# A change to a kernel

A Trainium2 kernel in raw Bass. Each change is traced through the code before it is run; then its result is given, and at the end why.

## The inputs

From the reference program:

~~~python
D_MODEL = 1024
BATCH = 1
SEQ = 512
DEPTH = 1
SB_HEADS = 16
SB_HEAD_DIM = 64
SB_WIDTH = SB_HEADS * SB_HEAD_DIM
RET_HEADS = 4
RET_QK_DIM = 256
RET_V_DIM = 2 * RET_QK_DIM
RET_QK_WIDTH = RET_HEADS * RET_QK_DIM
RET_V_WIDTH = RET_HEADS * RET_V_DIM
N_BRANCH = 2
BLOCK = 128
D_FF = -(-8 * D_MODEL // (3 * 256)) * 256
ROPE_BASE = 10000.0
EPS = 1e-6
N_MOD = 6
IN_SPLITS = (SB_WIDTH, 2 * SB_WIDTH, 3 * SB_WIDTH,
             3 * SB_WIDTH + RET_QK_WIDTH,
             3 * SB_WIDTH + 2 * RET_QK_WIDTH,
             3 * SB_WIDTH + 2 * RET_QK_WIDTH + RET_V_WIDTH,
             3 * SB_WIDTH + 2 * RET_QK_WIDTH + 2 * RET_V_WIDTH)
IN_WIDTH = 3 * SB_WIDTH + 2 * RET_QK_WIDTH + 2 * RET_V_WIDTH + N_BRANCH * D_MODEL
MEM_LEN = 256
MIX_WIDTH = D_MODEL
GDN_HEADS = 4
GDN_HEAD_DIM = 128
GDN_WIDTH = GDN_HEADS * GDN_HEAD_DIM
CFM_WIDTH = MIX_WIDTH - GDN_WIDTH
GDN_SHORT_CONV = 4
CHUNK = 64
CFM_KERNEL = 31
XATTN_HEADS = 4
D_FF_2 = 2816
FFN_CONV = 3
def setup_inputs(seed=0):
    out = dict(first_inputs(seed))
    for name, value in second_inputs(seed + 1).items():
        if name != "x":
            out[name + "_2"] = value
    return out
def setup_inputs(seed=0):
    import zlib
    import numpy as np
    out = dict(_drawn_inputs(seed))
    spreads = {}
    factors = {'g_norm1': 3.233,
     'b_branch': 8.0,
     'g_norm2': 3.221,
     'cfm_ln_b_2': 4.643,
     'ffn_conv_b_2': 3.966,
     'cfm_dw_b_2': 2.728}
    for name, (base, spread) in spreads.items():
        noise = np.random.default_rng([zlib.crc32(name.encode()), seed]).standard_normal(out[name].shape)
        drawn = base * np.exp(spread * noise) if base else spread * noise
        out[name] = jnp.asarray(drawn.astype(out[name].dtype))
    for name, factor in factors.items():
        out[name] = (out[name] * factor).astype(out[name].dtype)
    return out
~~~

## The kernel

This version passes the check below. Parts that the changes do not touch are left out, as marked.

~~~python
from contextlib import ExitStack, contextmanager
import numpy as np
import concourse.bass as bass
from concourse import mybir
F32 = mybir.dt.float32
F32R = mybir.dt.float32r
BF16 = mybir.dt.bfloat16
ALU = mybir.AluOpType
ACT = mybir.ActivationFunctionType
AX = mybir.AxisListType
P = 128
D = 1024
KT = D // P
T = 512
NB = T // P
# ... lines 16 to 44 left out
class At:
    def __init__(self, c, i=None, m=0):
        self.c, self.i, self.m = c, i, m
    def __add__(self, k):
        return At(self.c + k, self.i, self.m)
    def val(self):
        return self.c if self.i is None else self.i * self.m + self.c
    def slot(self, n):
        assert self.m % n == 0
        return self.c % n
    def div(self, n):
        assert self.m % n == 0
        return At(self.c // n, self.i, self.m // n)
class Count:
    def __init__(self, eng, sem):
        self.eng, self.sem, self.at = eng, sem, At(0)
    def own(self, ins):
        ins.then_inc(self.sem, 1)
        self.at = self.at + 1
        self.eng.wait_ge(self.sem, self.at.val())
    def next(self, n=1):
        self.at = self.at + n
        self.eng.wait_ge(self.sem, self.at.val())
    def skip(self, n=1):
        self.at = self.at + n
@contextmanager
def loop(eng, n, counts):
    start = [c.at.c for c, _ in counts]
    with eng.Fori(0, n) as i:
        for (c, per), s in zip(counts, start):
            c.at = At(s, i, per)
        yield i
        for (c, per), s in zip(counts, start):
            assert c.at.c == s + per, (str(c.sem), c.at.c - s, per)
    for (c, per), s in zip(counts, start):
        c.at = At(s + n * per)
# ... lines 81 to 85 left out
TILES = [
# ... lines 87 to 104 left out
U0, N_UNITS = starts(PHASES)
T0, _ = starts(TILES)
# ... lines 107 to 129 left out
def build_program(nc, dram):
    ctx = ExitStack()
    with ctx:
# ... lines 133 to 157 left out
        two_sums = fixed("two_sums", (P, KT + 1))
# ... lines 159 to 166 left out
        spare = fixed("spare", (P, T))
        rs_sb = spare[:]
        norm_at = at[0]
        sqacc = fixed("sqacc", (P, T))
        sqt = fixed("sqt", (P, T))
# ... lines 172 to 216 left out
        xt = [sqacc[:], sqt[:], gb[:], xt3[:]]
# ... lines 218 to 223 left out
        def product(m):
            return [sqacc[:], sqt[:], tn[:, 0, :], tn[:, 1, :], late[:, 0, :], late[:, 1, :], late[:, 2, :],
# ... lines 226 to 229 left out
        state = [spare[:], sqacc[:]]
        (memf, mem_hi, mem_lo, yv, kmt, vm, qx, px, pxt, xcols), _ = overlay(
            over, ("memf", (P, KT, MEM), F32), ("mem_hi", (P, KT, MEM), F32R), ("mem_lo", (P, KT, MEM), F32R),
            ("yv", (P, KT, T), F32), ("kmt", (P, KT, MEM), F32), ("vm", (P, 2, D), F32), ("qx", (P, KT, T), F32),
            ("px", (P, 2, NB, MEM), F32), ("pxt", (P, 2, 2 * T), F32), ("xcols", (P, 2, 3, NB), F32))
        (xo_hi, xo_lo, yv_o), _ = overlay(over, ("xo_hi", (P, KT, T), F32R), ("xo_lo", (P, KT, T), F32R),
                                          ("yv_o", (P, KT, T), F32))
        msq = bt[:, :, :].rearrange("p c n -> p (c n)")
        ht2 = sqt
        (g_hi, g_lo), _ = overlay(over, ("g_hi", (P, FT, T), F32R), ("g_lo", (P, FT, T), F32R))
        (yv2,), _ = overlay(x_at, ("yv2", (P, KT, T), F32))
        acc = ctx.enter_context(nc.psum_tensor("acc", [P, 2 * T], F32))
        aux = ctx.enter_context(nc.psum_tensor("aux", [P, 6 * T], F32))
        rs = aux[:, 5 * T:6 * T]
        def bank(t):
            b = t.slot(2)
            return acc[:, b * T:(b + 1) * T]
# ... lines 247 to 252 left out
        hi_ready, lo_ready, unit_used = sem("hi_ready"), sem("lo_ready"), sem("unit_used")
        acc_free = [sem("acc_free0"), sem("acc_free1")]
        S = {n: sem(n) for n in (
            "dve_step", "act_step", "pool_step",
# ... lines 257 to 263 stand in the diff
            "gate_ready", "msb_ready", "qk_rot", "rv_ready", "rsc_done", "rsc_ready", "oraw_ready",
            "oprod_ready", "orh_ready", "or_ready", "merged_f", "merged_hi", "merged",
            "resid_ready", "hidden_f", "hidden_hi", "hidden",
# ... lines 267 to 281 left out
        def _(sp_):
            def load(u):
                s = u.slot(RING)
                if u.i is not None or u.c >= RING:
                    sp_.wait_ge(lo_ready, (u + (1 - RING)).val())
                if u.i is None:
                    src = dram["weights"][u.c]
                else:
                    src = dram["weights"][bass.ds(u.val(), 1), :, :].rearrange("a p n -> (a p) n")
                sp_.dma_start(raw[s][:], src).then_inc(raw_loaded[s], 16)
# ... lines 292 to 310 left out
            with sp_.Fori(0, RET_H) as i:
                for j in range(16):
                    if 6 <= j < 14:
                        n = At(2 * KT + j - 6, i, 8)
                        sp_.wait_ge(S["ada_used"], n.val())
# ... lines 316 to 332 left out
        def _(pool):
            step = Count(pool, S["pool_step"])
            rsq, used = Count(pool, S["rsq_ready"]), Count(pool, S["rsq_used"])
            def add_square(k):
# ... lines 337 to 339 left out
                if k == KT - 1:
                    pool.sem_inc(S["sq_ready"], 1)
# ... lines 342 to 345 left out
            def split_lo(u):
                s = u.slot(RING)
                pool.wait_ge(hi_ready, (u + 1).val())
# ... lines 349 to 373 left out
            pool.sem_inc(S["cf_pool"], 1)
            for j in range(RING):
                split_lo(At(U0["mix_out"] + j))
            split_units(U0["mix_out"] + RING, U0["kv"])
            for j in range(AHEAD):
                split_lo(At(U0["kv"] + j))
            rsq.skip(KT)
            used.skip(KT - 1)
# ... lines 382 to 385 left out
        def _(act):
            step = Count(act, S["act_step"])
            own = {n: Count(act, S[n]) for n in S}
            def f(out, in_, func=ACT.Copy, **kw):
                return nc.scalar.activation(out, in_, func, **kw)
            def split_hi(u):
                if u.i is None and u.c >= NU:
                    return
                s = u.slot(RING)
                act.wait_ge(raw_loaded[s], (u.div(RING).val() + 1) * 16)
                if u.i is not None or u.c >= RING:
                    act.wait_ge(unit_used, (u + (1 - RING)).val())
                f(w_hi[s][:], raw[s][:]).then_inc(hi_ready, 1)
            def root(scale):
                own["stat_ready"].next()
                own["root_ready"].own(f(rcol[:, 0:NB], rs[:, 0:NB], ACT.Sqrt, scale=scale, bias=eps[:, 0:1]))
            def roots(sums, scale, dst, done, small=0):
                step.own(f(sums, sums, ACT.Ln, scale=scale, bias=eps[:, small:small + 1]))
                done.own(f(dst, sums, ACT.Exp, scale=-0.5))
# ... lines 405 to 408 left out
                                         bias=mod[:, shift * KT + k:shift * KT + k + 1]))
            def square_tile(k):
# ... lines 411 to 416 stand in the diff
                if k >= 3:
                    own["rsq_used"].next()
                own["rsq_ready"].own(f(aux[:, (2 + k % 2) * T:(3 + k % 2) * T] if k else sqacc[:], resid[:, k, :], ACT.Square))
                if k == KT - 1:
                    own["rsq_used"].next(2)
# ... lines 422 to 426 left out
            own["rsq_used"].next(2)
# ... lines 428 to 441 left out
            def qk_tile(u, t, dst, scale):
                split_hi(u + AHEAD)
                act.wait_ge(unit_used, (u + 1).val())
                own["qk_hi_ready"].own(f(dst[:], bank(t), scale=scale))
            qk_tile(u, At(0), qt_hi, SC)
            qk_tile(u + 1, At(1), kt_hi, 1.0)
            def pair(p):
# ... lines 449 to 465 left out
                    own["tile_done"].next()
# ... lines 467 to 479 left out
                act.wait_ge(unit_used, (u + 1).val())
                step.own(f(gates[:, p, :], bank(t), ACT.Identity, bias=cols[:, C0["b_branch"] + p:C0["b_branch"] + p + 1]))
                nc.scalar.sem_inc(acc_free[t.slot(2)], 1)
# ... lines 483 to 487 left out
                    own["tile_done"].next()
                    own["osb_hi_ready"].own(f(osb_hi[:, PAIRS - 1, :], bank(At(31))))
                split_hi(At(U0["sb_out"] + n + AHEAD))
            with loop(act, RET_H, [(own["rv_ready"], 4), (own["tile_done"], 8), (own["oraw_ready"], 4),
# ... lines 492 to 496 left out
                act.wait_ge(unit_used, (u0 + 8).val())
                for b in range(NB):
                    own["rv_ready"].own(f(rv[:, b, :], aux[:, (2 + b) * T:(3 + b) * T]))
                def gate(e):
                    split_hi(u0 + 8 + e + AHEAD)
                    act.wait_ge(unit_used, (u0 + 8 + e + 1).val())
                    own["gate_ready"].own(f(gate_t[:, e % 2, :], bank(At(e)), ACT.Silu))
                    nc.scalar.sem_inc(acc_free[e % 2], 1)
# ... lines 505 to 509 left out
                for e in range(RET_VT):
                    own["tile_done"].next()
                    own["oraw_ready"].own(f(oraw[:, e, :], bank(At(e))))
                    nc.scalar.sem_inc(acc_free[e % 2], 1)
# ... lines 514 to 520 left out
                own["tile_done"].skip(4)
                for j in range(4):
                    split_hi(u0 + 12 + j + AHEAD)
            with loop(act, 2, [(own["gate_ready"], 4), (own["merged_f"], 4), (own["merged_hi"], 4)]) as i:
                for n in range(4):
                    u = At(U0["merge"] + n, i, 4)
                    split_hi(u + AHEAD)
                    act.wait_ge(unit_used, (u + 1).val())
                    own["gate_ready"].own(f(gate_t[:, n % 2, :], bank(At(n)), ACT.Sigmoid,
                                            bias=cols[:, bass.ds(i * 4 + (C0["b_branch"] + KT + n), 1)]))
                    nc.scalar.sem_inc(acc_free[n % 2], 1)
# ... lines 532 to 539 left out
            with loop(act, FT // 2, [(own["gate_ready"], 2), (own["hidden_f"], 2), (own["hidden_hi"], 2)]) as i:
                for n in range(2):
                    u, t = At(U0["ff_in"] + 2 * n, i, 4), At(2 * n)
                    split_hi(u + AHEAD)
                    act.wait_ge(unit_used, (u + 1).val())
                    own["gate_ready"].own(f(gate_t[:, n, :], bank(t), ACT.Silu))
                    nc.scalar.sem_inc(acc_free[t.slot(2)], 1)
# ... lines 547 to 560 left out
            f(sqt[:], resid[:, KT - 1, :], ACT.Square).then_inc(S["sq_ready"], 1)
# ... lines 562 to 567 left out
            def free(t):
                nc.scalar.sem_inc(acc_free[t.slot(2)], 1)
# ... lines 570 to 693 left out
            for k in range(CFM_T):
                own["cfc_ready"].next()
                own["cfsq_ready"].own(f(cfin[:, k, 0:T], cfy[:, k, :], ACT.Square))
# ... lines 697 to 699 left out
            own["stat_ready"].next()
            roots(bank(At(T0["mix_out"] + 1)), 1.0 / (CFM_T * P), bank(At(T0["mix_out"] + 1)), own["rs_ready"])
# ... lines 702 to 714 left out
            own["memsq_ready"].own(f(msq, flat(memf[:, :, :]), ACT.Square))
            own["memstat_done"].next()
            roots(aux[:, 4 * T:4 * T + MEM], 1.0 / D, aux[:, 4 * T:4 * T + MEM], own["memroot_ready"])
            for n in range(1, 5):
                split_hi(At(U0["mix_out"] + n + AHEAD))
            own["memn_ready"].next()
# ... lines 721 to 726 stand in the diff
                split_hi(u + AHEAD)
                act.wait_ge(unit_used, (u + 1).val())
                own["km_ready"].own(f(kmt[:, n, :], bank(t)[:, 0:MEM]))
                free(t)
# ... lines 731 to 753 left out
            def values_hi(h):
                for d in range(2):
                    own["tile_done"].next()
                    own["xo_hi_ready"].own(f(xo_hi[:, 2 * h + d, :], bank(At(T0["xq"] + V_AT[2 * h + d]))))
            own["tile_done"].skip(6)
# ... lines 759 to 770 left out
            split_hi(At(U0["xo"] + AHEAD))
            values_hi(1)
            turned(2)
            exps(3)
            values_hi(2)
            turned(3)
# ... lines 777 to 782 stand in the diff
                own["res_ready"].next()
                own["norm_hi"].own(f(x_hi[:, k, :], resid[:, k, :], scale=norm_g[4][:, k:k + 1]))
                own["rsq_ready"].own(f(yv_o[:, k, :], resid[:, k, :], ACT.Square))
# ... lines 786 to 790 left out
            def first_tap(m, src, n):
# ... lines 792 to 794 left out
                own["conv0_ready"].own(f(tn[:, m, :], src, ACT.Identity, scale=w, bias=b))
# ... lines 796 to 798 left out
            def hidden_half(n):
                own["conv2_ready"].next()
                own["hidden_f"].next()
                own["hidden_hi"].own(f(at_tile(g_hi, n), ht2[:]))
            def at_tile(buf, k):
                return buf[:, bass.ds(k, 1), :].rearrange("p a n -> p (a n)")
# ... lines 805 to 815 left out
            with loop(act, FT // 2 - 2, [(own["scaled"], 4), (own["conv0_ready"], 4), (own["conv2_ready"], 4),
                                         (own["silu2_ready"], 2), (own["hidden_f"], 2), (own["hidden_hi"], 2)]) as i:
                for n in range(2):
                    for m in range(2):
                        split_hi(At(U0["up"] + 12 + 2 * n + m, i, 4))
                        first_tap(m, up_bank(8 + 2 * n + m), i * 4 + (8 + 2 * n + m))
                    gate_half()
# ... lines 823 to 828 stand in the diff
            own = {n: Count(dve, S[n]) for n in S}
            step = own["dve_step"]
            V = nc.vector
            def col(name, k):
                return cols[:, bass.ds(k + C0[name], 1)]
            def free(t):
                V.sem_inc(acc_free[t.slot(2)], 1)
            def at_tile(buf, k):
                return buf[:, bass.ds(k, 1), :].rearrange("p a n -> p (a n)")
            def take_rs():
                own["rs_ready"].next()
                step.own(V.tensor_copy(rs_sb, rs))
            def evict(dst, t, end=None):
                (end or step).own(V.tensor_tensor(dst, bank(t), rs_sb, ALU.mult))
                free(t)
            dve.wait_ge(S["consts_loaded"], 48)
            sm = {n: small[:, SM0[n]:SM0[n] + P] for n, _ in SMALL}
            ready = own["consts_ready"]
            step.own(V.memset(eps[:, 0:1], EPS))
            ready.own(V.memset(eps[:, 1:2], EPS * EPS))
            ready.own(V.tensor_copy(negtri_r[:], sm["neg_tri"]))
            ready.own(V.tensor_scalar(negone_r[:], sm["ones"], -1.0, None, ALU.mult))
            ready.own(V.tensor_copy(ident_b[:], sm["ident"]))
            ready.own(V.tensor_scalar(mask_b[:], sm["keep"], -NEG, NEG, ALU.mult, ALU.add))
            ready.own(V.tensor_scalar(causal_b[:], sm["tri"], -NEG, NEG, ALU.mult, ALU.add))
            def ada(w, dst, k):
                c = c_act[:, k:k + 1]
                if k == 0:
                    return V.tensor_scalar(dst[:], w, c, None, ALU.mult)
                return V.scalar_tensor_tensor(dst[:], w, c, dst[:], ALU.mult, ALU.add)
            def invert():
                own["root_ready"].next()
                own["recip_ready"].own(V.reciprocal(rcol[:, 0:NB], rcol[:, 0:NB]))
# ... lines 862 to 944 left out
            def rotate(u, dst):
                a, b = bank(At(0)), bank(At(1))
                dve.wait_ge(unit_used, (u + 1).val())
# ... lines 948 to 950 left out
                dve.wait_ge(unit_used, (u + 2).val())
# ... lines 952 to 964 left out
            own["tile_done"].skip(PAIRS)
            own["sq_ready"].skip(1)
            with loop(dve, RET_H, [(own["recip_ready"], 1), (own["rs_ready"], 1), (step, 10 + 3 + 6 + 1 + 1 + 16), (own["qk_rot"], 2), (own["ada_used"], 8), (own["ada1_loaded"], 16 * KT),
# ... lines 968 to 982 left out
                V.sem_inc(S["decay_free"], 1)
                own["decay_free"].skip()
# ... lines 985 to 996 left out
                step.own(V.tensor_tensor(mod[:, bass.ds(i * KT + 2 * KT, KT)], aux[:, 4 * T:4 * T + KT],
                                         cols[:, bass.ds(i * KT + (C0["b_ada"] + 2 * KT), KT)], ALU.add))
                own["tile_done"].skip(RET_VT)
                take_rs()
                for n in range(KT):
                    if n % 2 == 0:
                        own["tile_done"].next()
                    else:
                        dve.wait_ge(unit_used, (u0 + 12 + n // 2 + 1).val())
                    evict(sqt[:], At(n))
                    step.own(V.tensor_tensor(pret[:, n, :], pret[:, n, :], sqt[:], ALU.add))
            step.own(V.scalar_tensor_tensor(gain2[:], mod[:, 4 * KT:5 * KT], 1.0,
                                            cols[:, C0["g_norm2"]:C0["g_norm2"] + KT], ALU.add, ALU.mult))
            with loop(dve, 2, [(step, 4), (own["gate_ready"], 4), (own["merged_f"], 4), (own["merged_hi"], 4),
                               (own["merged"], 4)]) as i:
                for n in range(4):
                    own["gate_ready"].next()
                    m = mt[:, n % 2, :]
                    step.own(V.tensor_tensor(m, gate_t[:, n % 2, :], at_tile(pret, i * 4 + n), ALU.mult))
                    own["merged_f"].own(V.tensor_tensor(m, m, at_tile(msb, i * 4 + n), ALU.add))
# ... lines 1017 to 1028 stand in the diff
                    dve.wait_ge(unit_used, At(U0["out"] + n + 1, i, 4).val())
                    residual(At(n), i * 4 + n, 2)
            V.sem_inc(S["sq_ready"], 1)
            own["sq_ready"].skip()
            invert()
            norm(gain2, mod[:, 3 * KT:4 * KT])
            with loop(dve, FT // 2, [(own["gate_ready"], 2), (own["hidden_f"], 2), (own["hidden_hi"], 2),
                                     (own["hidden"], 2)]) as i:
                for n in range(2):
                    u, t = At(U0["ff_in"] + 2 * n + 1, i, 4), At(2 * n + 1)
                    own["gate_ready"].next()
                    dve.wait_ge(unit_used, (u + 1).val())
                    own["hidden_f"].own(V.tensor_tensor(ht[:, n, :], bank(t), gate_t[:, n, :], ALU.mult))
                    free(t)
                    own["hidden_hi"].next()
                    own["hidden"].own(V.tensor_tensor(at_tile(h_lo, i * 2 + n), ht[:, n, :],
                                                      at_tile(h_hi, i * 2 + n).bitcast(F32), ALU.subtract))
            g_f = cols[:, C0["g_final"]:C0["g_final"] + KT]
            step.own(V.tensor_tensor(two_sums[:, 0:KT], g_f, g_f, ALU.mult))
            step.own(V.tensor_scalar(two_sums[:, 0:KT], two_sums[:, 0:KT], EPS, None, ALU.add))
            step.own(V.memset(two_sums[:, KT:KT + 1], 1.0))
            step.own(V.tensor_tensor(gain1[:], g_f, cols[:, C0["norm_g"]:C0["norm_g"] + KT], ALU.mult))
            for n in range(KT):
                r = resid[:, n, :]
                if n % 4 < 3:
                    own["tile_done"].next()
# ... lines 1055 to 1057 left out
                own["res_ready"].own(V.scalar_tensor_tensor(r, bank(At(n)), mod[:, 5 * KT + n:5 * KT + n + 1], r,
                                                            ALU.mult, ALU.add))
                free(At(n))
                if n == 0:
# ... lines 1062 to 1073 stand in the diff
                                                          ALU.mult, ALU.subtract))
            def param(name, k=0, n=1):
                return cols[:, C0[name] + k:C0[name] + k + n]
# ... lines 1077 to 1085 left out
            def next_residual(y, gain, x_gain):
                own["rs_ready"].next()
                own["rsq_ready"].skip(KT)
                own["rsq_used"].skip(KT - 1)
                added = aux[:, 4 * T:5 * T]
                def low(k):
# ... lines 1092 to 1094 left out
                    own["rsq_ready"].next()
                    if k:
                        own["rsq_used"].own(V.tensor_tensor(sqacc[:], sqacc[:], aux[:, (2 + k % 2) * T:(3 + k % 2) * T], ALU.add))
                for k in range(KT):
                    if y is None:
                        own["res_ready"].own(V.scalar_tensor_tensor(resid[:, k, :], resid[:, k, :], gain[:, k:k + 1], rs,
                                                                    ALU.mult, ALU.mult))
                    else:
                        step.own(V.scalar_tensor_tensor(added, y[:, k, :], gain[:, k:k + 1], rs, ALU.mult, ALU.mult))
                        own["res_ready"].own(V.tensor_tensor(resid[:, k, :], resid[:, k, :], added, ALU.add))
# ... lines 1105 to 1107 left out
                V.sem_inc(S["sq_ready"], 1)
                own["sq_ready"].skip()
                invert()
                take_rs()
            def up_residual():
                own["rs_ready"].next()
# ... lines 1114 to 1123 left out
                    own["res_ready"].own(V.tensor_tensor(resid[:, k, :], resid[:, k, :], added, ALU.add))
# ... lines 1125 to 1131 left out
                V.sem_inc(S["sq_ready"], 1)
# ... lines 1133 to 1303 left out
            def next_state(c):
                after, add = state[c % 2], aux[:, 4 * T:5 * T]
# ... lines 1306 to 1313 left out
                own["s_ready"].own(V.tensor_tensor(after, after, add, ALU.add))
# ... lines 1315 to 1332 left out
            for k in range(CFM_T):
                own["cfc_ready"].own(V.scalar_tensor_tensor(cfy[:, k, :], bank(At(T0["mix_out"])), -1.0 / (CFM_T * P),
                                                            cfy[:, k, :], ALU.mult, ALU.add))
# ... lines 1336 to 1340 left out
            own["rs_ready"].next()
            for k in range(CFM_T):
                own["cfn_ready"].own(V.scalar_tensor_tensor(cfy[:, k, :], cfy[:, k, :], param("ln_g", k),
                                                            bank(At(T0["mix_out"] + 1)), ALU.mult, ALU.mult))
                if k == 0:
                    gated_output(2)
            for k in range(CFM_T):
                own["norm_hi"].next()
                own["xc_ready"].own(V.tensor_tensor(x_lo[:, GDN_H + k, :], cfy[:, k, :], x_hi[:, GDN_H + k, :].bitcast(F32),
                                                    ALU.subtract))
                if k == 1:
# ... lines 1352 to 1377 stand in the diff
                        ins = V.scalar_tensor_tensor(memf[:, k, :], memf[:, k, :], param("mem_g", k),
                                                     aux[:, 4 * T:4 * T + MEM], ALU.mult, ALU.mult)
                        (step if k < KT - 1 else own["memn_ready"]).own(ins)
# ... lines 1381 to 1387 stand in the diff
                dve.wait_ge(unit_used, U0["xq"] + n + 1)
                evict(qx[:, n, :], At(T0["xq"] + Q_AT[n]), own["qx_ready"])
# ... lines 1390 to 1402 left out
            def out_low(h):
                for d in range(2):
                    t, k = At(T0["xq"] + V_AT[2 * h + d]), 2 * h + d
                    own["xo_hi_ready"].next()
                    own["xo_ready"].own(V.tensor_tensor(xo_lo[:, k, :], bank(t), xo_hi[:, k, :].bitcast(F32), ALU.subtract))
                    free(t)
            own["tile_done"].skip(KT)
# ... lines 1410 to 1423 left out
            out_low(1)
            row_max(3)
# ... lines 1426 to 1440 stand in the diff
                dve.wait_ge(unit_used, (u + 1).val())
                src = up_bank(n)
                own["scaled"].own(V.tensor_tensor(src, src, rs_sb, ALU.mult))
            def up_taps(n, c):
                m, src = n % 2, up_bank(n)
                own["conv0_ready"].next()
                for d in range(1, CONV_F):
                    w, y = cols[:, bass.ds(c * CONV_F + (C0["ff_conv"] + CONV_F - 1 - d), 1)], tn[:, m, d:]
                    ins = V.scalar_tensor_tensor(y, src[:, 0:T - d], w, y, ALU.mult, ALU.add)
                    (step if d < CONV_F - 1 else own["conv2_ready"]).own(ins)
                j = n if n < 6 else (n - 6) % 4
                if j < 2:
                    V.sem_inc(acc_free[j], 1)
                elif j < 4:
                    V.sem_inc(S["up_free"], 1)
# ... lines 1456 to 1463 left out
            def up_low(k):
                own["hidden_hi"].next()
                own["hidden"].own(V.tensor_tensor(at_tile(g_lo, k), ht2[:], at_tile(g_hi, k).bitcast(F32), ALU.subtract))
# ... lines 1467 to 1470 left out
            with loop(dve, FT // 2 - 3, [(step, 4), (own["scaled"], 4), (own["conv0_ready"], 4), (own["conv2_ready"], 4),
# ... lines 1472 to 1474 left out
                    up_block(4 + n, At(U0["up"] + 8 + 2 * n, i, 4), i * 4 + (8 + 2 * n))
                    up_low(i * 2 + (4 + n))
# ... lines 1477 to 1491 stand in the diff
                step.own(V.scalar_tensor_tensor(yv2[:, k, :], yv2[:, k, :], norm_g[5][:, k:k + 1], rs, ALU.mult, ALU.mult))
                own["resid_ready"].own(V.tensor_tensor(resid[:, k, :], resid[:, k, :], yv2[:, k, :], ALU.add))
        @block.tensor
        def _(pe):
            own = {n: Count(pe, S[n]) for n in S}
            M = nc.tensor.matmul
            ones = small[:, SM0["ones"]:SM0["ones"] + P]
            ident = small[:, SM0["ident"]:SM0["ident"] + P]
            def wait_bank(t):
                if t.i is not None or t.c >= 2:
                    pe.wait_ge(acc_free[t.slot(2)], t.div(2).val())
            def weights(u):
                pe.wait_ge(lo_ready, (u + 1).val())
# ... lines 1505 to 1511 left out
            def pair_tiles(u, t, hi, lo, ready):
# ... lines 1513 to 1515 left out
                for k in range(KT):
                    ready.next()
                    for j, (wh, wl) in enumerate(w):
# ... lines 1519 to 1521 left out
            def lead(phase, t0, hi, lo, ready, between=None):
                u, t = At(U0[phase]), At(t0)
                pair_tiles(u, t, hi, lo, ready)
# ... lines 1525 to 1536 left out
            def token_tiles(u, banks, hi=x_hi, lo=x_lo, ready=None):
                for j in range(4):
                    wh, wl = weights(u + j)
                    for kk in range(2):
                        k = 2 * j + kk
                        if ready:
                            ready.next()
                        for b, bk in enumerate(banks):
# ... lines 1545 to 1548 left out
            def column_sums(at_, sources, blocks=NB):
                for k, src in enumerate(sources):
                    for b in range(blocks):
                        m = M(aux[:, at_ + b:at_ + b + 1], src[:, b * P:(b + 1) * P], ones[:, 0:1],
                              start=k == 0 and b == 0, stop=k == len(sources) - 1, skip_group_check=True)
# ... lines 1554 to 1559 left out
            def stat(sources=None):
                if sources is None:
                    own["sq_ready"].next()
                column_sums(5 * T, sources or [sqacc]).then_inc(S["stat_ready"], 1)
# ... lines 1564 to 1569 stand in the diff
            def modulation(src, m=0):
                for n in range(KT):
                    at_ = 4 * T + m * KT + n
                    ins = M(aux[:, at_:at_ + 1], src[:, n * P:(n + 1) * P], ones[:, 0:1], start=True, stop=True)
# ... lines 1574 to 1577 left out
            stat()
            spread_rs()
            own["ada_used"].next(KT)
            modulation(adac0[:, 1, :], 1)
            token_tiles(At(0), (0, 1, 2, 3), ready=own["x_ready"])
# ... lines 1583 to 1589 left out
            def values(t):
# ... lines 1591 to 1597 left out
                m.then_inc(S["tile_done"], 1)
            def log_a(h):
                own["sp_split"].next()
                for j in TRI_ORDER:
                    a, w = TRI_AT[j], TRI_W[j]
                    for part in (sp_hi[h], sp_lo[h]):
                        M(zp[h][:, a:a + w], negtri_r[:], part[:, a:a + w], start=False, stop=False, skip_group_check=True)
                        for l in range(j + 1, NB):
                            b, v = TRI_AT[l], TRI_W[l]
                            M(zp[h][:, a + w - v:a + w], negone_r[:], part[:, b:b + v],
                              start=False, stop=False, skip_group_check=True)
                    m = M(zp[h][:, a:a + P], ident_b[:], mask_b[:], start=False, stop=True, skip_group_check=True)
# ... lines 1610 to 1657 left out
            with loop(pe, RET_H, [(own["qk_rot"], 2), (own["rv_ready"], 4), (own["rsc_ready"], 1), (own["sq_ready"], 1), (own["recip_ready"], 1),
# ... lines 1659 to 1674 left out
                for e in range(RET_VT):
# ... lines 1676 to 1681 left out
                    m.then_inc(S["tile_done"], 1)
# ... lines 1683 to 1688 left out
                def project(n, e):
# ... lines 1690 to 1692 left out
                    if e == RET_VT - 1:
                        m.then_inc(unit_used if n % 2 else S["tile_done"], 1)
# ... lines 1695 to 1714 left out
            def down(phase, t0, hi, lo):
# ... lines 1716 to 1718 left out
                with pe.Fori(0, 2) as i:
                    for n in range(4):
                        t = At(t0 + n, i, 4)
                        wait_bank(t)
                        for k in range(FT):
                            if n == 0 and k >= FT - 2:
                                pe.wait_ge(S["hidden"], (done + (k + 3 - FT)).val())
# ... lines 1726 to 1736 left out
                            elif k == FT - 1:
                                m.then_inc(S["tile_done"], 1)
# ... lines 1739 to 1741 left out
            def two_stats():
# ... lines 1743 to 1745 left out
                M(rs, last, sqt[:], start=False, stop=True).then_inc(S["stat_ready"], 1)
                M(aux[:, 4 * T:5 * T], one, sqacc[:], start=True, stop=False)
                M(aux[:, 4 * T:5 * T], one, sqt[:], start=False, stop=True).then_inc(S["stat_ready"], 1)
# ... lines 1749 to 1771 left out
            def mask_row(c):
                own["egr_ready"].next()
                for h in range(GDN_H):
                    m = M(aux[:, c * T + h * P:c * T + (h + 1) * P], ident_b[:], causal_b[:], start=False, stop=True,
                          skip_group_check=True)
# ... lines 1777 to 1916 left out
            def output_sums(c):
# ... lines 1918 to 1920 left out
                M(rs, ones, kdec[:, c * T:(c + 1) * T], start=True, stop=True).then_inc(S["ostat_done"], 1)
# ... lines 1922 to 1929 left out
            def channel_squares():
# ... lines 1931 to 1934 left out
                m.then_inc(S["stat_ready"], 1)
            within(0)
            for c in range(NB):
# ... lines 1938 to 1942 left out
                if c:
                    own["nwt_ready"].next()
                    own["s_ready"].next()
                    for h in range(GDN_H):
                        hh = slice(h * P, (h + 1) * P)
                        m = M(aux[:, T + h * P:T + (h + 1) * P], nwt[c % 2][:, hh], before[:, hh], start=False, stop=True,
                              skip_group_check=True)
# ... lines 1950 to 1972 left out
            mix_u = At(U0["mix_out"])
            mix_banks = [bank(mix_t), bank(mix_t + 1), aux[:, 0:T], aux[:, 2 * T:3 * T]]
            mix_w = [weights(mix_u + n) for n in range(4)]
            def gated(n, first, end, last):
                out, (wh, wl) = mix_banks[n][:, first:end], mix_w[n]
                for k in range(GDN_H):
                    M(out, wt(wh, k), x_hi[:, k, first:end], start=n != 1 and first == 0 and k == 0, stop=False,
                      skip_group_check=True)
                    M(out, wt(wh, k), x_lo[:, k, first:end], start=False, stop=False, skip_group_check=True)
                    m = M(out, wt(wl, k), x_hi[:, k, first:end], start=False, stop=last and k == GDN_H - 1,
                          skip_group_check=True)
                return m
            def channels(n, k):
                out, (wh, wl) = mix_banks[n], mix_w[n]
                M(out, wt(wh, k), x_hi[:, k, :], start=n == 1 and k == GDN_H, stop=False, skip_group_check=True)
                M(out, wt(wh, k), x_lo[:, k, :], start=False, stop=False, skip_group_check=True)
                M(out, wt(wl, k), x_hi[:, k, :], start=False, stop=False, skip_group_check=True)
            def memory_sums():
                own["memsq_ready"].next()
                for k in range(KT):
                    m = M(aux[:, 4 * T:4 * T + MEM], ones, msq[:, k * MEM:(k + 1) * MEM], start=k == 0, stop=k == KT - 1)
# ... lines 1994 to 2005 left out
            for n in range(4):
                gated(n, 0 if n == 1 else half, T, True).then_inc(unit_used, 1)
                if n == 0:
# ... lines 2009 to 2015 stand in the diff
                if n == 0:
                    spread_rs()
            token_tiles(At(U0["kv"] + 8), (0, 1), mem_hi, mem_lo)
            stat()
            token_tiles(At(U0["kv"] + 12), (2, 3), mem_hi, mem_lo)
            spread_rs()
            own["x_ready"].next(KT)
            def queries(n):
                tile(At(U0["xq"] + n), At(T0["xq"] + Q_AT[n]), x_hi, x_lo)
# ... lines 2025 to 2043 left out
            def value(h):
                own["pxt_ready"].next()
                for d in range(2):
                    t, k = At(T0["xq"] + V_AT[2 * h + d]), 2 * h + d
# ... lines 2048 to 2051 left out
                    m.then_inc(S["tile_done"], 1)
            def project(n, first, end):
                wh, wl = weights(At(U0["xo"] + n))
# ... lines 2055 to 2089 left out
            project(0, 6, 8)
            project(1, 6, 8)
            project(2, 4, 8)
# ... lines 2093 to 2099 stand in the diff
                    m = three(up_bank(n), wt(wh, k), wt(wl, k), x_hi[:, k, :], x_lo[:, k, :], k == 0, k == KT - 1)
                if end == KT:
                    m.then_inc(unit_used, 1)
            wait_bank(At(T0["up"]))
            wait_bank(At(T0["up"] + 1))
# ... lines 2105 to 2108 left out
            stat()
            up_part(4, 0, KT // 2)
            spread_rs()
# ... lines 2112 to 2118 left out
            for n in (6, 7):
                wait_bank(At(T0["up"] + n - 4))
                up_tile(n, At(U0["up"] + n))
            with loop(pe, FT // 2 - 2, [(own["up_free"], 2)]) as i:
                for n in range(8, 12):
                    if n < 10:
                        own["up_free"].next()
                    else:
# ... lines 2127 to 2133 stand in the diff
def token_units(w):
    k, n = w.shape
    return w.reshape(k // (2 * P), 2, P, n // T, T).transpose(3, 0, 2, 1, 4).reshape(-1, P, UNIT)
# ... lines 2137 to 2221 left out
def kernel(**inputs):
# ... lines 2223 to 2226 left out
    dram = {n: nc.dram_tensor(f"in_{n}", a.shape, mybir.dt.from_np(a.dtype), kind="ExternalInput").ap()
            for n, a in arrays.items()}
    dram["out"] = nc.dram_tensor("out", (P, KT, T), F32, kind="ExternalOutput").ap()
# ... lines 2230 to 2233 left out
~~~

## The check

Each version is built for the chip and then run in the instruction-level simulator with its race detector on. The run must end, and the outputs must be finite and agree with the reference within bounds. A version can fail by a data race, a semaphore race, a deadlock, NaN or inf, wrong values, a read of memory that it has not written, or a refusal by the build. The simulator fills memory that was never written with NaN and refuses most reads of bytes that still belong to an earlier tile.

## Change 1, to the kernel above

~~~diff
--- before.py
+++ after.py
@@ -257,7 +257,7 @@
             "decay_free", "decay_loaded", "consts_loaded", "x_loaded", "tables_loaded", "consts_ready", "stored",
             "ada0_loaded0", "ada0_loaded1", "ada0_loaded2", "ada0_loaded3", "ada1_loaded", "ada_used",
             "ada_ready", "c_ready_act",
-            "sq_ready", "stat_ready", "root_ready", "recip_ready", "rs_ready", "res_ready", "rsq_ready", "rsq_used",
+            "sq_ready", "last_sq", "stat_ready", "root_ready", "recip_ready", "rs_ready", "res_ready", "rsq_ready", "rsq_used",
             "hs_ready", "hrecip_ready", "tap_ready", "tap_used", "normed", "norm_hi", "x_ready",
             "v_ready", "z_ready", "log_ready", "sp_ready", "sp_hi_ready", "sp_split",
             "log_a_ready", "prob_ready", "qk_hi_ready", "qk_ready", "vp_ready", "tile_done", "osb_hi_ready", "osb_ready",
@@ -411,6 +411,9 @@
                 if k >= 3:
                     own["rsq_used"].next()
                 own["rsq_ready"].own(f(tn[:, k % 2, :] if k else sqacc[:], resid[:, k, :], ACT.Square))
+            def last_square(src, u):
+                act.wait_ge(unit_used, u)
+                own["last_sq"].own(f(sqt[:], src, ACT.Square))
             def scaled_tile(k, gain):
                 own["res_ready"].next()
                 own["norm_hi"].own(f(x_hi[:, k, :], resid[:, k, :], scale=gain[:, k:k + 1]))
@@ -721,6 +724,7 @@
             own["mem_hi_ready"].own(f(mem_hi[:], memf[:]))
             for n in range(5, 8):
                 split_hi(At(U0["mix_out"] + n + AHEAD))
+            last_square(bank(At(T0["mix_out"] + 5)), U0["mix_out"] + 8)
             root(1.0 / D)
             for n in range(KT):
                 u, t = At(U0["kv"] + n), At(T0["kv"] + n)
@@ -777,6 +781,7 @@
             values_hi(3)
             for n in range(1, 8):
                 split_hi(At(U0["xo"] + n + AHEAD))
+            last_square(bank(At(T0["xo"] + 3)), U0["xo"] + 8)
             split_hi(At(U0["up"] + AHEAD))
             root(1.0 / D)
             for k in range(KT):
@@ -823,6 +828,7 @@
                     hidden_half(i * 2 + (4 + n))
             for u in range(U0["down"] + 1, U0["down"] + 24):
                 split_hi(At(u + AHEAD))
+            last_square(bank(At(T0["down"] + 7)), U0["down"] + 24)
             root(1.0 / D)
         @block.vector
         def _(dve):
@@ -1017,12 +1023,13 @@
                     own["merged_hi"].next()
                     own["merged"].own(V.tensor_tensor(at_tile(m_lo, i * 4 + n), m,
                                                       at_tile(m_hi, i * 4 + n).bitcast(F32), ALU.subtract))
+            squares = aux[:, 4 * T:5 * T]
             def residual(t, k, gate, last=None):
                 r = at_tile(resid, k)
                 step.own(V.scalar_tensor_tensor(r, bank(t), mod[:, bass.ds(k + gate * KT, 1)], r, ALU.mult, ALU.add))
                 free(t)
-                step.own(V.tensor_tensor(sqt[:], r, r, ALU.mult))
-                step.own(V.tensor_tensor(sqacc[:], sqacc[:], sqt[:], ALU.add))
+                step.own(V.tensor_tensor(squares, r, r, ALU.mult))
+                step.own(V.tensor_tensor(sqacc[:], sqacc[:], squares, ALU.add))
             step.own(V.memset(sqacc[:], 0.0))
             with loop(dve, 2, [(step, 12)]) as i:
                 for n in range(4):
@@ -1062,12 +1069,12 @@
                     step.own(V.tensor_tensor(sqacc[:], r, r, ALU.mult))
                     step.own(V.tensor_scalar(spare[:], sqacc[:], two_sums[:, 0:1], None, ALU.mult))
                 elif not last:
-                    step.own(V.tensor_tensor(sqt[:], r, r, ALU.mult))
-                    step.own(V.scalar_tensor_tensor(spare[:], sqt[:], two_sums[:, n:n + 1], spare[:], ALU.mult, ALU.add))
+                    step.own(V.tensor_tensor(squares, r, r, ALU.mult))
+                    step.own(V.scalar_tensor_tensor(spare[:], squares, two_sums[:, n:n + 1], spare[:], ALU.mult, ALU.add))
                     if n < KT - 2:
-                        step.own(V.tensor_tensor(sqacc[:], sqacc[:], sqt[:], ALU.add))
+                        step.own(V.tensor_tensor(sqacc[:], sqacc[:], squares, ALU.add))
                     else:
-                        V.tensor_tensor(sqacc[:], sqacc[:], sqt[:], ALU.add).then_inc(S["sq_ready"], 1)
+                        V.tensor_tensor(sqacc[:], sqacc[:], squares, ALU.add).then_inc(S["sq_ready"], 1)
                         own["sq_ready"].skip(2)
                 own["norm_hi"].next()
                 own["x_ready"].own(V.scalar_tensor_tensor(x_lo[:, n, :], r, gain1[:, n:n + 1], x_hi[:, n, :].bitcast(F32),
@@ -1352,26 +1359,31 @@
                     output_low(2)
             gated_output(3)
             output_low(3)
-            def sublayer_tile(t, dst):
-                step.own(V.tensor_copy(dst, bank(t)))
-                free(t)
-                step.own(V.tensor_tensor(sqt[:], dst, dst, ALU.mult))
-                step.own(V.tensor_tensor(sqacc[:], sqacc[:], sqt[:], ALU.add))
-            def end_squares():
-                V.sem_inc(S["sq_ready"], 1)
-                own["sq_ready"].skip()
-            step.own(V.memset(sqacc[:], 0.0))
-            def sublayer_sums(dst):
-                step.own(V.tensor_tensor(sqt[:], dst, dst, ALU.mult))
-                step.own(V.tensor_tensor(sqacc[:], sqacc[:], sqt[:], ALU.add))
+            def sublayer_tile(n, src, dst, home, t=None):
+                if n == KT - 1:
+                    own["last_sq"].next()
+                    step.own(V.tensor_copy(dst, src))
+                    own["sq_ready"].skip()
+                else:
+                    step.own(V.tensor_copy(dst, src))
+                    step.own(V.tensor_tensor(home, src, dst, ALU.mult))
+                if t is not None:
+                    free(t)
+                if n == 0:
+                    step.own(V.tensor_copy(sqacc[:], home))
+                elif n < KT - 1:
+                    step.own(V.tensor_tensor(sqacc[:], sqacc[:], home, ALU.add))
+                if n == KT - 2:
+                    V.sem_inc(S["sq_ready"], 1)
             for n in range(KT):
-                dve.wait_ge(unit_used, U0["mix_out"] + n + 1)
+                if n < KT - 1:
+                    dve.wait_ge(unit_used, U0["mix_out"] + n + 1)
                 if n in (2, 3):
                     b = (0, 2)[n - 2]
-                    step.own(V.tensor_copy(yv[:, n, :], aux[:, b * T:(b + 1) * T]))
-                    sublayer_sums(yv[:, n, :])
+                    sublayer_tile(n, aux[:, b * T:(b + 1) * T], yv[:, n, :], aux[:, 3 * T:4 * T])
                 else:
-                    sublayer_tile(At(T0["mix_out"] + (n if n < 2 else n - 2)), yv[:, n, :])
+                    t = At(T0["mix_out"] + (n if n < 2 else n - 2))
+                    sublayer_tile(n, bank(t), yv[:, n, :], aux[:, 3 * T:4 * T], t)
                 if n == 0:
                     own["memroot_ready"].next()
                     for k in range(KT):
@@ -1381,7 +1393,6 @@
                 elif n == 5:
                     own["mem_hi_ready"].next()
                     own["mem_ready"].own(V.tensor_tensor(mem_lo[:], memf[:], mem_hi[:].bitcast(F32), ALU.subtract))
-            end_squares()
             invert()
             next_residual(yv, norm_g[1], norm_g[2])
             def queries(n):
@@ -1426,15 +1437,14 @@
             normalize(3)
             out_low(2)
             out_low(3)
-            step.own(V.memset(sqacc[:], 0.0))
             for n in range(KT):
-                dve.wait_ge(unit_used, U0["xo"] + n + 1)
+                if n < KT - 1:
+                    dve.wait_ge(unit_used, U0["xo"] + n + 1)
                 if n < 4:
-                    step.own(V.tensor_copy(yv_o[:, n, :], aux[:, n * T:(n + 1) * T]))
-                    sublayer_sums(yv_o[:, n, :])
+                    sublayer_tile(n, aux[:, n * T:(n + 1) * T], yv_o[:, n, :], squares)
                 else:
-                    sublayer_tile(At(T0["xo"] + n - 4), yv_o[:, n, :])
-            end_squares()
+                    t = At(T0["xo"] + n - 4)
+                    sublayer_tile(n, bank(t), yv_o[:, n, :], squares, t)
             invert()
             up_residual()
             def up_scaled(n, u):
@@ -1477,15 +1487,13 @@
             for n in range(FT - 2, FT):
                 up_block(n, At(U0["up"] + 2 * n), 2 * n, ahead=n < FT - 1)
                 up_low(n)
-            step.own(V.memset(sqacc[:], 0.0))
-            with loop(dve, 2, [(step, 12), (own["tile_done"], 3)]) as i:
-                for n in range(4):
-                    if n < 3:
-                        own["tile_done"].next()
-                    else:
-                        dve.wait_ge(unit_used, At(U0["down"] + 12, i, 12).val())
-                    sublayer_tile(At(T0["down"] + n, i, 4), at_tile(yv2, i * 4 + n))
-            end_squares()
+            for n in range(KT):
+                if n % 4 < 3:
+                    own["tile_done"].next()
+                elif n < KT - 1:
+                    dve.wait_ge(unit_used, U0["down"] + 12 * (n // 4 + 1))
+                t = At(T0["down"] + n)
+                sublayer_tile(n, bank(t), yv2[:, n, :], squares, t)
             invert()
             own["rs_ready"].next()
             for k in range(KT):
@@ -1564,6 +1572,13 @@
             def spread_rs():
                 own["recip_ready"].next()
                 spread(5 * T, 0).then_inc(S["rs_ready"], 1)
+            def two_part_stat():
+                for k, (src, ready) in enumerate(((sqacc, own["sq_ready"]), (sqt, own["last_sq"]))):
+                    ready.next()
+                    for b in range(NB):
+                        m = M(aux[:, 5 * T + b:5 * T + b + 1], src[:, b * P:(b + 1) * P], ones[:, 0:1],
+                              start=k == 0 and b == 0, stop=k == 1, skip_group_check=True)
+                m.then_inc(S["stat_ready"], 1)
             def stat_spread():
                 stat()
                 spread_rs()
@@ -2009,7 +2024,7 @@
                     memory_sums()
             for n in range(4, 8):
                 tile(mix_u + n, mix_t + (n - 2), x_hi, x_lo)
-            stat()
+            two_part_stat()
             own["mem_ready"].next()
             for n in range(KT):
                 tile(At(U0["kv"] + n), At(T0["kv"] + n), mem_hi, mem_lo, width=MEM)
@@ -2093,7 +2108,8 @@
             project(3, 4, 8)
             for n in range(4, KT):
                 tile(At(U0["xo"] + n), At(T0["xo"] + n - 4), xo_hi, xo_lo)
-            stat_spread()
+            two_part_stat()
+            spread_rs()
             def up_part(n, first, end):
                 wh, wl = weights(At(U0["up"] + n))
                 for k in range(first, end):
@@ -2127,7 +2143,8 @@
                         wait_bank(At(T0["up"] + n - 6, i, 2))
                     up_tile(n, At(U0["up"] + n, i, 4))
             down("down", T0["down"], g_hi, g_lo)
-            stat_spread()
+            two_part_stat()
+            spread_rs()
 def feature_units(w):
     k, n = w.shape
     return w.reshape(k // P, P, n // P, P).transpose(2, 1, 0, 3).reshape(n // P, P, k)
~~~

### Trace

1. Hunks in order.
- Semaphore table: adds `last_sq`.
- ACT: adds `last_square(src, u)`, which waits for `unit_used` and squares a PSUM bank into `sqt`. It is called before `root` in mix_out, xo and down.
- DVE: adds `squares = aux[:, 4T:5T]`; `residual` and the ff_out loop put squares there instead of in `sqt`.
- DVE `sublayer_tile` is rewritten with a PSUM `home` (aux bank 3 for mix_out, bank 4 for xo and down). The memsets, `sublayer_sums` and `end_squares` go.
- The down loop is unrolled from `Fori(0, 2)`.
- PE: adds `two_part_stat`, summing `sqacc` then `sqt` into aux 5T..5T+3; it replaces three statistics.

2. Operand legality. `tensor_tensor(home, src, dst)` reads PSUM `src` and SBUF `dst` and writes fp32 PSUM. `tensor_tensor(sqacc, sqacc, home)` and `scalar_tensor_tensor(spare, squares, col, spare)` have one PSUM tensor each. The Trainium skill's PSUM page allows one PSUM tensor input per VectorE instruction and wants 4-byte writes. `residual` squares `r` from SBUF. All legal.

3. Arithmetic of `sublayer_tile`. n=0: dst copied, home = y0², sqacc = home. n=1..6: home = yn², sqacc grows; after n=6 it holds seven squares and `sq_ready` rises by 1. n=7: only the copy; ACT's `sqt` holds y7². Does dropping the memset leave sqacc unwritten? No: n=0 overwrites every column. The n=6 increment follows `step.own`, which waits for the add, so it is a true completion.

4. Counts. `sq_ready`: one increment (n=6) and one DVE `skip()` (n=7) per phase, one `next()` on PE, as before. `last_sq`: ACT raises it to 1, 2, 3; DVE and PE each wait for 1, 2, 3. ACT waits for its own increment and the next comes a phase later, so different increments cannot meet one wait. `residual` has three step increments per tile, 4 × 3 = 12, matching `(step, 12)`. In down, `tile_done` is taken at n=0,1,2,4,5,6, six times, against 2 × 3 before. n=3 waits for U0+12; n=7 leans on `last_sq`, which ACT raises after U0+24, equal to the old second-trip value.

5. Can ACT deadlock by waiting for all units? Mix_out: splits of `mix_out + 5..7 + AHEAD` and `mem_hi` are issued before the wait; PE needs splits only through mix_out+7. Xo and down also do their splits first, and `split_hi(up + AHEAD)` is needed only later. The `root` that follows already depended on a statistic issued by PE after those units. PE increments `unit_used` before reaching `two_part_stat`, so there is no cycle.

6. Banks at n=7. ACT reads bank(T0+5), bank(xo+3) or bank(down+7). DVE copies that same bank only after `last_sq.next()`, so ACT and DVE reads do not overlap. Meanwhile DVE at n=6 is in the other acc slot. PE may start the next tile in the slot freed by n=6, not in the one ACT reads; that one is freed after DVE's copy. `free(t)` for n<7 comes after both reads of `src`. Closed.

7. `sqt` readers before ACT overwrites it. `ht2 = sqt`, so the down phase is the delicate one: `up_low` on DVE reads `ht2` for the last g tile. PE waits `hidden` for the last k values, and that increment comes from that very subtraction; `unit_used` U0+24 follows. In mix_out, DVE's `output_low(3)` feeds the matmuls ending at unit 8, so earlier temporary users precede. In xo, the previous `sqt` use is PE's part two of the mix statistic, far behind on PE's queue. The ff_out `f(sqt[:], resid..., Square)` was read by `two_stats`, before any mix_out matmul. ACT's `sqt` write no longer meets a DVE `sqt` write there either.

8. Next writer after `two_part_stat` reads. `sqacc` is rewritten by ACT's k=0 square in `next_residual`, behind `res_ready`, `rs_ready`, `recip_ready` and `stat_ready`, the last raised by the final matmul. `ht2` writes come later along the same chain. Closed.

9. Home bank in mix_out, aux 3. `mix_banks` are acc 0, acc 1, aux 0 and aux 2; memory sums and their roots use aux 4, which explains the separate home. DVE's last home use is n=6, before `sq_ready`. Token tiles into banks (2, 3) follow `two_part_stat` on PE, so they are ordered. Before n=0, the chunk outputs (`o_done`) wrote aux 3; the output chain of chunk 3 ends in `x_lo`, which PE consumed before `unit_used` mix_out+1. The exact ACT readers stand in left-out lines; the printed chain suggests they are finished.

10. Bank 4 elsewhere. Xo: project accumulators are aux 0..3; n=0 waits xo+1, issued after `value(3)`, which needed `pxt_ready`, so any transposes were consumed. Down: the previous holder is `added`, also DVE. Out phase: modulation columns at 4T were read by DVE inside the RET loop, and PE then runs `out` on acc. Ff_out: `two_stats` writes aux 4 only after `sq_ready`, raised by the add that reads `squares` at n=6; n=7 does not touch `squares`. Could a left-out line put another engine on bank 4? None printed does, at those times.

11. `two_part_stat` bits. start is true only at k=0, b=0: it clears bank 5's bits, columns b=1..3 overwrite since clear, and k=1 adds to all four. This is the pattern of `column_sums`; the PSUM page states that a matmul without first_mm overwrites where the bit is clear and adds where it is set. Two column sources give the sum of eight squares. `invert` and `spread_rs` are unchanged, and spreading over 5T waits for `recip_ready`, after ACT's root read.

12. Weighing. Values, counts and acc slots close on printed lines. The riskiest new access is DVE's write to aux 3 at mix_out n=0, followed by ACT's overwrite of `sqt` in down; the first is ordered by `unit_used` mix_out+1 after the chunk-3 chain, the second by `S["hidden"]` before the last down matmul. The remaining doubt is in left-out users of banks 3 and 4. The forecast is a pass.

Verdict before the run: it passes the check (chance of passing: 82 in 100).

### Result

The version passed the check. It also gave the right result on a Trainium2 chip.

## Why change 1 passed

A near version failed with a semaphore race:

~~~text
SemaphoreRace: Activation (I-2854) increments semaphore 127:sq_ready from 9 to 10 and is not ordered after PE (I-11099)'s wait for it >= 9, which can be met by DVE (I-5419) (incremented it to 9) and also by this update: on hardware the wait may pass after either.
~~~

From that version to this one:

~~~diff
--- before.py
+++ after.py
@@ -258,5 +258,5 @@
             "ada0_loaded0", "ada0_loaded1", "ada0_loaded2", "ada0_loaded3", "ada1_loaded", "ada_used",
             "ada_ready", "c_ready_act",
-            "sq_ready", "stat_ready", "root_ready", "recip_ready", "rs_ready", "res_ready", "rsq_ready", "rsq_used",
+            "sq_ready", "last_sq", "stat_ready", "root_ready", "recip_ready", "rs_ready", "res_ready", "rsq_ready", "rsq_used",
             "hs_ready", "hrecip_ready", "tap_ready", "tap_used", "normed", "norm_hi", "x_ready",
             "v_ready", "z_ready", "log_ready", "sp_ready", "sp_hi_ready", "sp_split",
@@ -414,5 +414,5 @@
             def last_square(src, u):
                 act.wait_ge(unit_used, u)
-                f(sqt[:], src, ACT.Square).then_inc(S["sq_ready"], 1)
+                own["last_sq"].own(f(sqt[:], src, ACT.Square))
             def scaled_tile(k, gain):
                 own["res_ready"].next()
@@ -1362,6 +1362,7 @@
             def sublayer_tile(n, src, dst, home, t=None):
                 if n == KT - 1:
-                    own["sq_ready"].next(2)
+                    own["last_sq"].next()
                     step.own(V.tensor_copy(dst, src))
+                    own["sq_ready"].skip()
                 else:
                     step.own(V.tensor_copy(dst, src))
@@ -1573,6 +1574,6 @@
                 spread(5 * T, 0).then_inc(S["rs_ready"], 1)
             def two_part_stat():
-                for k, src in enumerate((sqacc, sqt)):
-                    own["sq_ready"].next()
+                for k, (src, ready) in enumerate(((sqacc, own["sq_ready"]), (sqt, own["last_sq"]))):
+                    ready.next()
                     for b in range(NB):
                         m = M(aux[:, 5 * T + b:5 * T + b + 1], src[:, b * P:(b + 1) * P], ones[:, 0:1],
~~~

The delicate place is the statistic now built from two engines' sums: DVE's `sqacc` (tiles 0 to 6) and ACT's `sqt` (tile 7). Each has its own semaphore. DVE raises `sq_ready` at `n == KT - 2`; ACT raises `last_sq` through `own["last_sq"].own(f(sqt[:], src, ACT.Square))`. In `two_part_stat`, PE waits on `sq_ready` before the `sqacc` columns and on `last_sq` before the `sqt` columns, so each wait has one possible source.

The near version had ACT increment `sq_ready` too: `f(sqt[:], src, ACT.Square).then_inc(S["sq_ready"], 1)`. ACT's square waits only for `unit_used`, not for DVE's sum, so the two increments were unordered. The message shows it: PE's wait for `sq_ready` >= 9 could be met by DVE (I-5419) or by Activation (I-2854). Had ACT's come first, PE could have read `sqacc` before DVE finished it. Which of the three phases the message names is not printed.

The deciding rule, from the message, is that an increment able to meet a wait must be ordered after that wait, or after the increments that the wait counted, if another increment was meant to meet it. With `last_sq`, the next ACT increment comes a phase later, behind the statistic that consumed this one. DVE's `own["last_sq"].next()` also keeps its copy of the last bank after ACT's read. The simulator and the chip run both passed.

The trace in hindsight. The forecast was right. Step 4 decided it: `last_sq` goes to 1, 2, 3 with one wait per phase on DVE and PE, and `sq_ready` keeps a single source in the three changed phases. It did not set out why sharing `sq_ready` would race. Step 7 says "DVE's `output_low(3)` feeds the matmuls ending at unit 8, so earlier temporary users precede"; that rests partly on left-out lines. Step 9's "the printed chain suggests they are finished" and step 10's "issued after `value(3)`, which needed `pxt_ready`" also lean on left-out lines. The pass settles those doubts about banks 3 and 4 for the simulator, and the chip result was right too.

To carry over. When a sum is split between two engines, check that each partial result has its own semaphore, or that the two increments are ordered, before one engine waits for them in turn.
